# A change to a kernel

A Trainium2 kernel in raw Bass for eight cores. Each change is traced through the code before it is run; then its result is given, and at the end why.

## The inputs

From the reference program:

~~~python
D_MODEL = 1024
BATCH = 1
SEQ = 16384
DEPTH = 1
DEC_BATCH = 128
DEC_SEQ = 1
PAST_LEN = 16384
D_MIX = D_MODEL
D_ATTN = D_MIX // 2
D_POOL = D_MIX - D_ATTN
HEAD_DIM = 64
N_HEADS = D_ATTN // HEAD_DIM
N_KV_HEADS = 2
GROUP = N_HEADS // N_KV_HEADS
D_KV = N_KV_HEADS * HEAD_DIM
WINDOW = 128
BLOCK = 128
POOL_WINDOWS = (2, 4, 8, 16)
N_POOL_GROUPS = len(POOL_WINDOWS)
POOL_GROUP_DIM = D_POOL // N_POOL_GROUPS
POOL_STATE = max(POOL_WINDOWS) - 1
D_IN_PROJ = D_ATTN + 2 * D_KV + D_ATTN + D_POOL + D_POOL
EPS = 1e-6
NEG_INF = -1e30
def setup_inputs(seed: int = 0) -> dict:
    key = jax.random.key(seed)
    ks = jax.random.split(key, 16)
    f32 = jnp.float32
    return {
        "x_prompt": jax.random.normal(ks[0], (BATCH, SEQ, D_MODEL), f32),
        "x_sample": jax.random.normal(ks[1], (DEC_BATCH, DEC_SEQ, D_MODEL), f32),
        "cache_k": jax.random.normal(ks[2], (DEPTH, DEC_BATCH, WINDOW, N_KV_HEADS, HEAD_DIM), f32),
        "cache_v": jax.random.normal(ks[3], (DEPTH, DEC_BATCH, WINDOW, N_KV_HEADS, HEAD_DIM), f32),
        "state_pool": jax.random.normal(ks[4], (DEPTH, DEC_BATCH, POOL_STATE, D_POOL), f32),
        "norm_w": 1.0 + 0.02 * jax.random.normal(ks[5], (DEPTH, D_MODEL), f32),
        "w_in": jax.random.normal(ks[6], (DEPTH, D_MODEL, D_IN_PROJ), f32) * D_MODEL ** -0.5,
        "q_norm_w": 1.0 + 0.02 * jax.random.normal(ks[7], (DEPTH, HEAD_DIM), f32),
        "k_norm_w": 1.0 + 0.02 * jax.random.normal(ks[8], (DEPTH, HEAD_DIM), f32),
        "sinks": 0.5 * jax.random.normal(ks[9], (DEPTH, N_HEADS), f32),
        "w_pool": jax.random.normal(ks[10], (DEPTH, N_POOL_GROUPS, POOL_GROUP_DIM, POOL_GROUP_DIM), f32) * POOL_GROUP_DIM ** -0.5,
        "pool_scale": 1.0 + 0.02 * jax.random.normal(ks[11], (DEPTH, D_POOL), f32),
        "w_out": jax.random.normal(ks[12], (DEPTH, D_MIX, D_MODEL), f32) * D_MIX ** -0.5,
    }
~~~

## The kernel

This version passes the check below. Parts that the changes do not touch are left out, as marked.

~~~python
import numpy as np
from contextlib import ExitStack
import concourse.bass as bass
import concourse.mybir as mybir
from concourse.bass_utils import run_bass_kernel_spmd
F32 = mybir.dt.float32
BF16 = mybir.dt.bfloat16
AF = mybir.ActivationFunctionType
ALU = mybir.AluOpType
AX = mybir.AxisListType
NCORE = 8
DM = 1024
SEQ = 16384
TOK = SEQ // NCORE
TT = 512
NTILE = TOK // TT
NSMP = 128 // NCORE
NCOL = 2304
EPS = 1e-6
POOLW = (2, 4, 8, 16)
C_QW, C_KW, C_PS, C_SK, C_RC, C_DM, NCF, F_ID = 0, 1, 2, 6, 10, 74, 138, 458
NCST1, NCST = NCF + 64, 586
C_ID, C_MP, C_MC, C_MF, C_BLK = 0, 128, 256, 384, 512
K, V, U0, Q0, GA0, GP0 = 0, 1, 2, 6, 10, 14
HALO, SMP = "h", "s"
WIDTH = {HALO: 128, SMP: NSMP, 0: TT, 1: TT, 2: TT, 3: TT}
NORMW = {**WIDTH, SMP: 5 * NSMP}
XBLK = ([(0, b * 128, 128) for b in range(4)] + [(HALO, 0, 128)] + [(1, b * 128, 128) for b in range(4)]
        + [(SMP, 0, NSMP)] + [(t, b * 128, 128) for t in range(2, NTILE) for b in range(4)])
XLAST = {0: 3, HALO: 4, 1: 8, SMP: 9, 2: 13, 3: 17}
XFIRST = {0: 0, 1: 5, 2: 10, 3: 14}
XHALO, XSMP = 4, 9
XBUF = [n for n in range(18) if n not in (XHALO, XSMP)]
NX = len(XBLK)
NBANK = 4
NXB = 4
DENSE = [0, 1, 2, 3]
LAST = NTILE - 1
_CACHE = {}
SMPJ = [K] + list(range(Q0, Q0 + 4)) + list(range(U0, U0 + 4)) + list(range(GA0, GA0 + 8))
SMPV = 18 * NSMP
GATES = list(range(GP0, GP0 + 4)) + list(range(GA0, GA0 + 4))
ENGINES = ("PE", "ACT", "DVE", "POOL", "SP")
TOOK = {"group": 1.43, "nrm": 0.25, "pp": 0.42, "xt": 0.07, "sc": 0.31, "pv": 0.49, "small": 0.5}
LAG = {"z": 0.21, "nrm": 0.69, "ln": 0.02, "nq": 2.08, "pp": 2.83, "pp_out": 0.02, "out": 0.44, "xh": 1.71,
       "xt": 3.28, "xe": 0.1, "sc": 0.47, "mk": 1.43, "ea": 0.02, "el": 1.07, "eb": 2.4, "mix": 2.12}
BLOCKS = {0: (0.27, 4.18, 1.13, 4.54), 1: (0.02, 8.3, 2.69, 6.86), 2: (0.85, 6.62, 3.5, 6.99),
          3: (-0.2, 5.14, 2.66, 4.6)}
ROWS = {0: (0.01, 1.54), HALO: (6.52, -0.44), 1: (44.0, 1.52), SMP: (2.19, 0.42), 2: (3.39, 3.23), 3: (5.46, 9.03)}
WORDER = [0, 3, 4, 5, 6, 2, 1, 8, 7]
LANDED = [2.7, 11.7, 22.5, 26.0, 32.3, 38.9, 40.5, 41.4, 45.4]
X1GATE = [6, 7, 9, 9]
MISC = {"att0": 37.0, "pool0": 45.0, "snk": 14.27, "kt": 12.42, "hist": 17.02, "snu": 24.79, "spl": 29.7,
        "spp": 30.05, "ssc": 24.33, "sgs": 0.42}
START = [(0, K), (0, V), (0, Q0), (0, Q0 + 1), (HALO, K), (HALO, V), (0, Q0 + 2), (0, Q0 + 3), (0, GA0), (0, GA0 + 3),
         (0, GA0 + 1), (0, GA0 + 2), (0, U0), (HALO, U0), (0, U0 + 1), (0, U0 + 2), (0, U0 + 3), (1, V), (1, K),
         (0, GP0 + 1), (0, GP0), (0, GP0 + 2), (0, GP0 + 3), (1, Q0), (1, U0), (1, Q0 + 1), (1, U0 + 1), (1, Q0 + 2),
         (1, U0 + 2), (1, Q0 + 3), (1, U0 + 3), (SMP, K)]
BESIDE = {1: [V, K, None, Q0, None, Q0 + 1, None, U0, None, Q0 + 2, None, U0 + 2, U0 + 3, U0 + 1, None, None, Q0 + 3,
              None],
          2: [K, None, None, None, Q0, U0 + 1, V, Q0 + 1, None, None, U0 + 2, U0, Q0 + 2, None, Q0 + 3, U0 + 3, None,
              None],
          3: [None] * 16}
def is_qk(j):
    return j == K or Q0 <= j < GA0
class Line:
    def __init__(self):
        self.marks = {engine: [] for engine in ENGINES}
        self.now = 0.0
        self.due = []
        self.pool_free = 0.0
        self.banks = [[None, 0.0] for _ in range(NBANK)]
        self.bank_of, self.before = {}, {}
        self.norms = 0
    def on(self, engine, time, *step):
        self.marks[engine].append((time, step))
    def pe(self, took, *step):
        self.on("PE", self.now, *step)
        self.now += took
    def later(self, time, make, *args):
        self.due.append((time, make, args))
        self.due.sort(key=lambda d: d[0])
    def fill(self):
        while self.due and self.due[0][0] <= self.now:
            _, make, args = self.due.pop(0)
            make(self, *args)
    def pass_time(self, until=None):
        nxt = [self.due[0][0]] if self.due else []
        self.now = max(self.now, min(nxt + ([until] if until is not None else [])))
        self.fill()
    def rows_due(self, src):
        return any(make == row_transpose and XBLK[args[0]][0] == src for _, make, args in self.due)
    def arrive(self, time):
        while self.now < time:
            self.pass_time(time)
    def flush(self):
        while self.due:
            self.pass_time()
    def take_bank(self, *label):
        while True:
            free = [b for b in self.banks if b[1] is not None]
            bank = min(free, key=lambda b: b[1]) if free else None
            if bank and bank[1] <= self.now:
                break
            self.pass_time(bank[1] if bank else None)
        self.bank_of[label], self.before[label] = self.banks.index(bank), bank[0]
        bank[0], bank[1] = label, None
    def read_out(self, time, *label):
        self.banks[self.bank_of[label]][1] = time
    def steps(self, engine):
        return [step for _, step in sorted(self.marks[engine], key=lambda m: m[0])]
def norm_matmul(line, src, j):
    line.take_bank("nrm", src, j)
    line.pe(TOOK["nrm"] if src in DENSE else 0.1, "nrm", src, j)
    t = line.now
    line.on("ACT", t + LAG["ln"], "nrm", src, j)
    line.read_out(t + 1.0, "nrm", src, j)
    line.on("DVE", t + LAG["nq"], "nq", src, j)
    line.read_out(t + LAG["nq"] + 0.9, "z", src, j)
    line.norms -= 1
def pool_proj(line, src, g):
    line.take_bank("pp", src, g)
    line.pe(TOOK["pp"] if src in DENSE else 0.1, "pp", src, g)
    line.on("DVE", line.now + LAG["pp_out"], "pp", src, g)
    line.read_out(line.now + LAG["pp_out"] + 0.85, "pp", src, g)
def project(line, src, j):
    half = TOOK["group"] / 2 if src in DENSE else 2.0 if src == SMP else 0.25
    while is_qk(j) and line.norms == 2 or line.rows_due(src):
        line.pass_time()
    line.take_bank("z", src, j)
    line.pe(half, "z1", src, j)
    if src in DENSE:
# ... lines 133 to 139 left out
    else:
        line.read_out(end + LAG["z"] + 0.7, "z", src, j)
    if U0 <= j < Q0 and src in DENSE:
        g = j - U0
        start = max(end + 1.0, line.pool_free)
        line.on("POOL", start, "ps", src, g)
# ... lines 146 to 150 left out
def output(line, src, b, nh):
    line.take_bank("out", src, b, nh)
    line.pe(TOOK["group"] / 2, "out1", src, b, nh)
    line.fill()
    line.pe(TOOK["group"] / 2, "out", src, b, nh)
    line.on("DVE", line.now + LAG["out"], "out", src, b, nh)
    line.read_out(line.now + LAG["out"] + 0.9, "out", src, b, nh)
    if nh == 1:
        line.on("SP", line.now + 1.2, "out", src, b, nh)
    line.fill()
def row_transpose(line, n):
    line.take_bank("xt", n)
    line.pe(TOOK["xt"], "xt", n)
    line.on("DVE", line.now + LAG["xe"], "xe", n)
    line.read_out(line.now + LAG["xe"] + 0.85, "xt", n)
def rows_in(line, n, time):
    line.on("ACT", time, "xs", n)
    line.on("DVE", time + LAG["xh"], "xh", n)
    line.on("SP", time + LAG["xh"] + 1.5, "xh", n)
    line.later(time + LAG["xt"], row_transpose, n)
def scores(line, t, s):
    line.pe(TOOK["sc"], "sc", t, s)
    line.on("ACT", line.now + LAG["sc"], "sc", t, s)
    line.on("DVE", line.now + LAG["mk"], "mk", t, s)
def weighted(line, t, b):
    line.pe(TOOK["pv"], "pv", t, 2 * b)
    line.pe(TOOK["pv"], "pv", t, 2 * b + 1)
    end = line.now
    line.on("DVE", end + LAG["ea"], "ea", t, b)
    line.on("ACT", end + LAG["el"], "el", t, b)
    line.on("DVE", end + LAG["eb"], "eb", t, b)
    line.on("POOL", end + LAG["mix"], "eb", t, b)
def attention_block(line, t, b, base):
    first, every, second, lag = BLOCKS[t]
    time = base + first + every * b
    line.later(time, scores, t, 2 * b)
    line.later(time + second, scores, t, 2 * b + 1)
    line.later(time + lag, weighted, t, b)
def startup(line):
    for n in range(4):
        rows_in(line, n, ROWS[0][0] + ROWS[0][1] * n)
    rows_in(line, XHALO, ROWS[HALO][0])
    for b in range(4):
        attention_block(line, 0, b, MISC["att0"])
    line.pool_free = MISC["pool0"]
    for src, j in START:
        for gi in (1, 2) if (src, j) == (HALO, U0) else () if src == SMP else (j // 2,):
            line.arrive(LANDED[WORDER.index(gi)])
        project(line, src, j)
        if (src, j) == (HALO, U0):
            for i in range(4):
                rows_in(line, XFIRST[1] + i, ROWS[1][0] + ROWS[1][1] * i)
        if (src, j) == (0, GP0 + 3):
            base = line.now
            line.on("SP", base + 1.0, "xr0")
            line.on("SP", base + 12.0, "sld")
            line.on("POOL", max(base + 0.2, line.pool_free), "uh", 1)
            rows_in(line, XSMP, base + ROWS[SMP][0])
            for i in range(4):
                rows_in(line, XFIRST[2] + i, base + ROWS[2][0] + ROWS[2][1] * i)
    line.flush()
def gates(line, t):
    if t == 1:
        line.on("ACT", line.now + MISC["sgs"], "sgs")
    for j in GATES:
        project(line, t, j)
        if t == 2 and j == GP0 + 1:
            sample_merge(line)
        if t == 2 and GA0 <= j < GA0 + 2:
            output(line, SMP, 0, j - GA0)
def attention(line, t):
    nxt, prv, base = t + 1, t - 1, line.now
# ... lines 223 to 227 left out
    for b in range(4):
        attention_block(line, t, b, base)
        if t + 2 < NTILE:
            rows_in(line, XFIRST[t + 2] + b, base + ROWS[3][0] + ROWS[3][1] * b)
    if t == 1:
        sample_in(line, base)
# ... lines 234 to 239 left out
def small(line, kind, *rest):
    line.take_bank(kind, *rest)
    line.pe(TOOK["small"], kind, *rest)
    line.on("DVE", line.now + 0.25, kind, *rest)
    line.on("SP", line.now + 1.2, kind, *rest)
    line.read_out(line.now + 1.1, kind, *rest)
def sample_scores(line, hh):
    line.take_bank("ssc", hh)
    line.pe(0.5, "ssc", hh)
    line.on("ACT", line.now + 0.25, "ssc", hh)
    line.read_out(line.now + 0.9, "ssc", hh)
    line.on("DVE", line.now + 1.0, "ssc", hh)
def sample_merge(line):
    line.take_bank("sden")
    line.take_bank("sx")
    line.pe(2.4, "spv")
    line.on("DVE", line.now + 0.25, "sepi")
    line.read_out(line.now + 1.5, "sden")
    line.read_out(line.now + 1.5, "sx")
def sample_in(line, base):
    line.later(base + MISC["snk"], small, "snk")
    line.later(base + MISC["snu"], small, "snu")
    for a in range(2):
        line.later(base + MISC["kt"] + 3 * a, small, "kt", a)
        line.later(base + MISC["hist"] + 3 * a, small, "hist", a)
    for g in range(4):
        line.on("DVE", base + MISC["spl"] + 0.2 * g, "spl", g)
        line.later(base + MISC["spp"] + g, pool_proj, SMP, g)
    line.later(base + MISC["ssc"], sample_scores, 0)
    line.later(base + MISC["ssc"] + 1, sample_scores, 1)
def make_order():
    line = Line()
    startup(line)
    for t in range(1, NTILE):
        if t == LAST:
            line.on("SP", line.now + 1, "fin_kv")
            line.later(line.now + 5, small, "fin_u")
        gates(line, t)
        attention(line, t)
    return line
# ... lines 280 to 311 left out
class Queue:
    def __init__(self, handle):
        self.h = handle
        self.seen = {}
    def wait_ge(self, sem, value):
        if self.seen.get(id(sem), 0) < value:
            self.seen[id(sem)] = value
            self.h.wait_ge(sem, value)
def build_program():
    nc = bass.Bass("TRN2", target_bir_lowering=False)
    def din(name, shape):
        return nc.dram_tensor(name, list(shape), F32, kind="ExternalInput").ap()
    def dout(name, shape):
        return nc.dram_tensor(name, list(shape), F32, kind="ExternalOutput").ap()
# ... lines 326 to 328 left out
    cv = din("cv", [NSMP, 128, 128])
    sp_in = din("sp", [NSMP, 15, 512])
    w_in = din("w_in", [128, 18, 8, 128])
    w_out = din("w_out", [DM, DM])
    w_pool = din("w_pool", [4, 128, 128])
# ... lines 334 to 345 left out
    C = Counts(orders)
    nrm_list = [("z", s[1], s[2]) for s in orders["PE"] if s[0] == "nrm"]
    nth = C.nth
    N = NSMP
    with ExitStack() as es:
        def sb(name, shape, dt=F32):
            return es.enter_context(nc.sbuf_tensor(name, list(shape), dt))
        def sem(name):
            return es.enter_context(nc.semaphore(name))
        win = sb("win", [128, 18, 8, 128], BF16)
        wout = sb("wout", [128, 8, DM], BF16)
        wpool = sb("wpool", [128, 4, 128], BF16)
# ... lines 358 to 365 left out
        xr = [sb(f"xr{i}", [128, DM]) for i in range(2)]
        hn = [sb(f"hn{i}", [128, DM], BF16) for i in range(2)]
        st = [sb(f"st{i}", [128, 4]) for i in range(NXB)]
        hT = [sb(f"hT{i}", [128, 8, TT], BF16) for i in range(2)]
        hTs = sb("hT2", [128, 8, NSMP], BF16)
        sq = [sb(f"sq{i}", [128, TT], BF16) for i in range(2)]
        lnb = [sb(f"lnb{i}", [128, TT]) for i in range(2)]
        qTn = [sb(f"qTn{i}", [128, 4, TT], BF16) for i in range(2)]
        qTs = sb("qTn2", [128, 4, NSMP], BF16)
        kTn = sb("kTn", [128, 128 + TOK], BF16)
        kTf = sb("kTf", [128, 128])
        Vall = sb("Vall", [128, TOK // 128 + 1, 128], BF16)
        vlf = sb("vlf", [128, 128])
        uT = sb("uT", [128, 4, 16 + TT])
        pta = sb("pta", [128, 16 + TT])
        ptb = sb("ptb", [128, 16 + TT])
        dT = sb("dT", [128, 4, TT], BF16)
        dfix = sb("dfix", [128, 16])
        PT = [sb(f"PT{i}", [128, 2, TT], BF16) for i in range(2)]
        rden = sb("rden", [128, TT])
        mixT = [sb(f"mixT{i}", [128, 8, TT], BF16) for i in range(2)]
        ysb = [sb(f"ysb{i}", [128, DM]) for i in range(2)]
        ckb = sb("ckb", [128, NSMP, 128], BF16)
        cvb = sb("cvb", [128, NSMP, 128], BF16)
        KT = ckb
        spf = sb("spf", [120, 2, 512])
        usf = spf[0:16, 0, :]
        hs = sb("hs", [128, 4, NSMP])
        PTs = sb("PTs", [128, 2, NSMP, 4], BF16)
        pnf = sb("pnf", [16, 2, 4, NSMP])
        pnb = sb("pnb", [16, 2, 4, NSMP], BF16)
        vsf = sb("vsf", [16, 128])
        vsb = sb("vsb", [16, 128], BF16)
        ksf = sb("ksf", [16, 128])
        rdens = sb("rdens", [128, NSMP, 4])
        oTs = sb("oTs", [128, NSMP, 4])
        kTs = sb("kTs", [128, NSMP], BF16)
        kTfs = sb("kTfs", [128, NSMP])
        smp = sb("smp", [128, 12, NSMP])
        uTs, sgas, sgps = smp[:, 0:4, :], smp[:, 4:8, :], smp[:, 8:12, :]
        dTs = sb("dTs", [128, 4, NSMP], BF16)
        mixTs = sb("mixTs", [128, 8, NSMP], BF16)
        B = [es.enter_context(nc.psum_tensor(f"B{i}", [128, 512], F32)) for i in range(4)]
        BS = es.enter_context(nc.psum_tensor("BS", [128, 1024], F32))
        BPV = es.enter_context(nc.psum_tensor("BPV", [128, 512], F32))
        BDEN = es.enter_context(nc.psum_tensor("BDEN", [128, 512], F32))
        cstb = cst[:, NCF:F_ID].bitcast(BF16)
        identb = cstb[:, C_ID:C_ID + 128]
        identf = cst[:, F_ID:F_ID + 128]
        blkb = cstb[:, C_BLK:C_BLK + 128]
        mask_p = cstb[:, C_MP:C_MP + 128]
        mask_f = cstb[:, C_MF:C_MF + 128]
        mask_c = cstb[:, C_MC:C_MC + 128]
        epsc = eps1[:, 0:1]
        nw_row, one_row = sgp[0:1, 0:2, :].rearrange("p g t -> p (g t)"), sgp[0:1, 2, 0:128]
        w_out_v = w_out.rearrange("(m p) c -> p m c", p=128)
        s_cst, s_cst2, s_nw = sem("cst_in"), sem("cst2_in"), sem("nw_in")
        s_xb = [sem(f"xb_in{i}") for i in range(NXB)]
        s_xo = [sem(f"xo_in{i}") for i in range(2)]
        s_xr = [sem(f"xr_in{i}") for i in range(2)]
        s_win = [sem(f"win_in{i}") for i in range(9)]
        s_wout = [sem(f"wout_in{i}") for i in range(8)]
        s_wpool, s_ck, s_cv, s_spf = sem("wpool_in"), sem("ck_in"), sem("cv_in"), sem("spf_in")
        s_y = [sem(f"y_out{i}") for i in range(2)]
        s_misc, s_nps = sem("small_out"), sem("new_pool_row_out")
        s_ones, s_esink = sem("ones_made"), sem("esink_made")
        s_eps, s_nwp, s_nwb = sem("eps_made"), sem("nw_spread"), sem("nwb_made")
        s_ssq, s_slog, s_rstd, s_hn = sem("row_sumsq"), sem("row_log"), sem("row_rstd"), sem("hn_made")
        s_fill, s_act, s_dve = sem("bank_filled"), sem("bank_read_act"), sem("bank_read_dve")
        s_sq, s_rn = sem("sq_made"), sem("qk_rstd_made")
        s_uh, s_psum, s_shift, s_dT, s_fix = (sem("u_head_copied"), sem("pool_sums_made"), sem("pool_shift_step"),
                                              sem("dT_made"), sem("dfix_step"))
        s_sc, s_ex, s_mk, s_pv = sem("scores_filled"), sem("exp_made"), sem("mask_done"), sem("pv_filled")
        s_den, s_rlog, s_rden, s_oT, s_mixa = (sem("den_read"), sem("den_log"), sem("rden_made"), sem("oT_made"),
                                               sem("mix_attn_made"))
        s_smp = sem("smp_copied")
        s_pnb, s_rds, s_sstep, s_dTs, s_mixs = (sem("smp_pnb_made"), sem("smp_rden_step"),
                                                       sem("smp_pool_step"), sem("smp_dT_made"), sem("smp_mix_made"))
        def bank_free(q, label):
            old = line.before[label]
            if old in C.by_act:
                q.wait_ge(s_act, C.by_act[old])
            elif old is not None:
                q.wait_ge(s_dve, C.by_dve[old])
        def bank_of(label):
            return B[line.bank_of[label]]
        def half_bank(label):
            return B[line.bank_of[label]][:].bitcast(BF16)
        def x_slot(n):
            if n in (XHALO, XSMP):
                i = 0 if n == XHALO else 1
                return ysb[i], s_xo[i], 16
            i = XBUF.index(n)
            return xb[i % NXB], s_xb[i % NXB], 16 * (i // NXB + 1)
        def hT_of(src):
            return hTs if src == SMP else hT[1 if src == HALO else src % 2]
        def kcol(t):
            return 128 + t * TT
        block = es.enter_context(nc.Block())
        @block.tensor
        def _(h):
            pe = Queue(h)
            pe.wait_ge(s_nw, 16)
            pe.wait_ge(s_eps, 2)
            h.matmul(BPV[:], one_row, nw_row[:, 0:512], start=True, stop=True).then_inc(s_nwp, 1)
            h.matmul(BDEN[:], one_row, nw_row[:, 512:1024], start=True, stop=True).then_inc(s_nwp, 1)
            pe.wait_ge(s_cst, 16)
            for step in orders["PE"]:
                kind = step[0]
                if kind == "xt":
                    n = step[1]
                    rows = XBLK[n][2]
                    pe.wait_ge(s_hn, nth[("xh", n)])
                    bank_free(pe, step)
                    for k in range(8):
                        ins = h.transpose(half_bank(step)[:, k * 128:k * 128 + rows], hn[n % 2][0:rows, k * 128:(k + 1) * 128],
                                          identb[0:rows, 0:rows])
                    ins.then_inc(s_fill, 1)
                elif kind in ("z1", "z"):
                    src, j = step[1], step[2]
                    T = WIDTH[src]
                    H = hT_of(src)
                    bank = bank_of(("z", src, j))
                    half = 0 if kind == "z1" else 1
                    if (src, j) == (0, V):
                        pe.wait_ge(s_dve, C.by_dve[("xt", XFIRST[0] + 1 + 2 * half)])
                    if kind == "z1":
                        if (src, j) != (0, V):
                            pe.wait_ge(s_dve, C.by_dve[("xt", XLAST[src])])
                        for gi in range(9) if src == SMP else (1, 2) if (src, j) == (HALO, U0) else (j // 2,):
                            pe.wait_ge(s_win[gi], 16)
                        bank_free(pe, ("z", src, j))
                    if src == SMP:
                        for i in range(9 * half, 9 * half + 9):
                            for k in range(8):
                                if i < 17:
                                    h.matmul(bank[:, i * N:(i + 1) * N], win[:, SMPJ[i], k, :], H[:, k, :],
                                             start=(k == 0), stop=(k == 7))
                                else:
                                    ins = h.matmul(bank[0:N, SMPV:SMPV + 128], H[:, k, :], win[:, V, k, :],
                                                   start=(k == 0), stop=(k == 7))
                    elif (src, j) == (HALO, U0):
                        for g in range(2 * half, 2 * half + 2):
                            for k in range(8):
                                ins = h.matmul(bank[:, g * 16:(g + 1) * 16], win[:, U0 + g, k, :], H[:, k, 112:128],
                                               start=(k == 0), stop=(k == 7))
                    elif j == V:
                        nblk = T // 128
                        for bi in range(half * nblk // 2, (half + 1) * nblk // 2):
                            for k in range(8):
                                ins = h.matmul(bank[:, bi * 128:(bi + 1) * 128],
                                               H[:, k, bi * 128:bi * 128 + 128], win[:, j, k, :],
                                               start=(k == 0), stop=(k == 7))
                    else:
                        for k in range(4 * half, 4 * half + 4):
                            ins = h.matmul(bank[:, 0:T], win[:, j, k, :], H[:, k, 0:T],
                                           start=(k == 0), stop=(k == 7))
                    if kind == "z":
                        ins.then_inc(s_fill, 1)
                elif kind == "nrm":
                    src, j = step[1], step[2]
                    T = NORMW[src]
                    pe.wait_ge(s_cst2, 16)
                    pe.wait_ge(s_sq, nth[step])
                    bank_free(pe, step)
                    h.matmul(bank_of(step)[:, 0:T], blkb, sq[(nth[step] - 1) % 2][:, 0:T], start=True, stop=True).then_inc(s_fill, 1)
                elif kind == "pp":
                    src, g = step[1], step[2]
                    T = WIDTH[src]
                    pe.wait_ge(s_wpool, 16)
                    if src == SMP:
                        pe.wait_ge(s_dTs, nth[("spl", g)])
                        D = dTs
                    else:
                        pe.wait_ge(s_dT, nth[("pd", src, g)])
                        D = dT
                    bank_free(pe, step)
                    h.matmul(bank_of(step)[:, 0:T], wpool[:, g, :], D[:, g, 0:T], start=True, stop=True).then_inc(s_fill, 1)
                elif kind == "sc":
                    t, bi, pc, n = step[1], step[2] // 2, step[2] % 2, nth[step]
                    q0, kc = bi * 128, kcol(t) + bi * 128 - 128 + 128 * pc
                    pe.wait_ge(s_dve, C.by_dve[("z", t, K)])
                    pe.wait_ge(s_dve, C.by_dve[("z", t, Q0 + 3)])
                    if n > 1:
                        pe.wait_ge(s_ex, n - 1)
                    for hh in range(2):
                        hp = slice(64 * hh, 64 * hh + 64)
                        ins = h.matmul(BS[:, hh * 512:(hh + 1) * 512].rearrange("p (c q) -> p c q", c=4),
                                       kTn[hp, kc:kc + 128], qTn[t % 2][hp, :, q0:q0 + 128],
                                       start=True, stop=True, tile_position=(64 * hh, 0))
                    ins.then_inc(s_sc, 1)
# ... lines 557 to 575 left out
                elif kind in ("out1", "out"):
                    src, b, nh = step[1], step[2], step[3]
                    mx, rows = (mixTs, N) if src == SMP else (mixT[src % 2], 128)
                    bank = bank_of(("out", src, b, nh))
                    if kind == "out1":
                        if src == SMP:
                            pe.wait_ge(s_mixs, 1)
                        else:
# ... lines 584 to 607 left out
                elif kind == "snk":
                    pe.wait_ge(s_dve, C.by_dve[("z", SMP, K)])
                    bank_free(pe, step)
                    h.transpose(bank_of(step)[0:N, 0:128], kTfs[:, 0:N], identf).then_inc(s_fill, 1)
# ... lines 612 to 617 left out
                elif kind == "ssc":
                    hh = step[1]
                    hp = slice(64 * hh, 64 * hh + 64)
                    pe.wait_ge(s_dve, C.by_dve[("kt", 1)])
                    pe.wait_ge(s_dve, C.by_dve[("z", SMP, K)])
                    bank_free(pe, step)
                    bank = bank_of(step)
# ... lines 625 to 656 left out
                elif kind == "fin_u":
                    pe.wait_ge(s_act, C.by_act[("z", LAST, U0 + 3)])
                    bank_free(pe, step)
                    for g in range(4):
# ... lines 661 to 663 left out
        def _(h):
# ... lines 665 to 672 left out
            for step in orders["ACT"]:
                kind = step[0]
                if kind == "xs":
                    n = step[1]
                    rows = XBLK[n][2]
                    X, H, ST = x_slot(n)[0], hn[n % 2][:], st[n % NXB]
                    act.wait_ge(*x_slot(n)[1:])
                    if n <= 3:
                        H = mixT[1][:, 2 * n:2 * n + 2, :].rearrange("p g t -> p (g t)")
# ... lines 682 to 695 left out
                elif kind == "z":
                    src, j = step[1], step[2]
                    T = WIDTH[src]
                    bank = bank_of(step)
                    act.wait_ge(s_fill, C.filled[step])
                    if is_qk(j):
                        T = NORMW[src]
# ... lines 703 to 705 left out
                        h.activation(out=sq[i % 2][:, 0:T], in_=bank[:, 0:T], func=AF.Square).then_inc(s_sq, 1)
                        if src == SMP:
                            h.activation(out=vsf[:], in_=bank[0:N, SMPV:SMPV + 128], func=AF.Copy)
                            h.activation(out=vsb[:], in_=bank[0:N, SMPV:SMPV + 128], func=AF.Copy)
                            h.activation(out=smp[:], in_=bank[:, 5 * N:17 * N].rearrange("p (j b) -> p j b", b=N),
                                         func=AF.Copy).then_inc(s_smp, 1)
                    elif j == V:
                        vb, nblk = (0, 1) if src == HALO else (1 + src * 4, 4)
                        if src == LAST:
                            h.activation(out=vlf[:], in_=bank[:, 384:512], func=AF.Copy)
                        h.activation(out=Vall[:, vb:vb + nblk, :],
                                     in_=bank[:, 0:T].rearrange("p (b d) -> p b d", b=nblk),
                                     func=AF.Copy).then_inc(s_act, 1)
                    elif src == HALO:
                        h.activation(out=uT[:, :, 0:16], in_=bank[:, 0:64].rearrange("p (g t) -> p g t", g=4),
                                     func=AF.Copy).then_inc(s_act, 1)
                    elif j < Q0:
                        if src > 0:
                            act.wait_ge(s_uh, src)
                            act.wait_ge(s_dT, 4 * src)
                        h.activation(out=uT[:, j - U0, 16:16 + T], in_=bank[:, 0:T], func=AF.Copy).then_inc(s_act, 1)
                    else:
                        if j < GP0:
# ... lines 729 to 739 left out
                elif kind == "nrm":
                    src, j = step[1], step[2]
                    T = NORMW[src]
                    i = nth[step] - 1
                    L = lnb[i % 2]
# ... lines 745 to 773 left out
        def _(h):
# ... lines 775 to 783 left out
            for step in orders["DVE"]:
# ... lines 785 to 800 left out
                elif kind == "nq":
                    src, j = step[1], step[2]
                    T = WIDTH[src]
                    i = nth[("nrm", src, j)] - 1
                    L = lnb[i % 2]
                    bank = bank_of(("z", src, j))
                    dve.wait_ge(s_rn, i + 1)
                    if src == SMP:
                        h.scalar_tensor_tensor(out=kTs[:], in0=bank[:, 0:N], scalar=cst[:, C_KW:C_KW + 1],
                                               in1=L[:, 0:N], op0=ALU.mult, op1=ALU.mult)
# ... lines 811 to 815 left out
                    else:
                        wcol = C_KW if j == K else C_QW
                        k0 = 0 if src == HALO else kcol(src)
                        out = kTn[:, k0:k0 + T] if j == K else qTn[src % 2][:, j - Q0, :]
                        ins = h.scalar_tensor_tensor(out=out, in0=bank[:, 0:T], scalar=cst[:, wcol:wcol + 1],
                                                     in1=L[:, 0:T], op0=ALU.mult, op1=ALU.mult)
# ... lines 822 to 842 left out
                elif kind == "pp":
                    src, g = step[1], step[2]
                    T = WIDTH[src]
                    mx, sg = (mixTs, sgps) if src == SMP else (mixT[src % 2], sgp)
                    dve.wait_ge(s_fill, C.filled[step])
                    if src == SMP:
                        dve.wait_ge(s_smp, 2)
                    else:
# ... lines 851 to 875 left out
                elif kind == "out":
                    src, b, nh = step[1], step[2], step[3]
                    m = C.oblk.index((src, b))
                    rows = N if src == SMP else 128
                    dve.wait_ge(s_fill, C.filled[step])
                    dve.wait_ge(s_xr[m % 2], 16 * (m // 2 + 1))
                    if m >= 2:
                        dve.wait_ge(s_y[m % 2], 16 * (m // 2))
                    h.tensor_tensor(out=ysb[m % 2][0:rows, nh * 512:(nh + 1) * 512], in0=bank_of(step)[0:rows, :],
                                    in1=xr[m % 2][0:rows, nh * 512:(nh + 1) * 512], op=ALU.add).then_inc(s_dve, 1)
                elif kind == "kt":
                    dve.wait_ge(s_fill, C.filled[step])
                    h.tensor_copy(out=KT[:, step[1] * 8:(step[1] + 1) * 8, :],
                                  in_=half_bank(step).rearrange("p (b j) -> p b j", b=8)).then_inc(s_dve, 1)
                elif kind == "hist":
                    dve.wait_ge(s_fill, C.filled[step])
                    a = step[1]
                    for g in range(4):
                        ins = h.tensor_reduce(
                            out=hs[:, g, a * 8:(a + 1) * 8],
                            in_=bank_of(step)[:, g * 128:g * 128 + 120].rearrange("p (b t) -> p b t", t=15)[:, :, 16 - POOLW[g]:15],
                            axis=AX.X, op=ALU.add)
                    ins.then_inc(s_dve, 1)
                elif kind == "snk":
                    dve.wait_ge(s_fill, C.filled[step])
                    h.tensor_copy(out=ksf[:], in_=bank_of(step)[0:N, 0:128]).then_inc(s_dve, 1)
                elif kind == "snu":
                    dve.wait_ge(s_fill, C.filled[step])
                    h.tensor_copy(out=usf, in_=bank_of(step)[0:N, :]).then_inc(s_dve, 1)
                elif kind == "ssc":
                    hh = step[1]
                    dve.wait_ge(s_act, C.by_act[step])
                    h.tensor_tensor(out=pnb[:, hh].rearrange("p c b -> p (c b)"),
                                    in0=pnf[:, hh].rearrange("p c b -> p (c b)"), in1=cst[0:N, C_DM:C_DM + 64],
                                    op=ALU.mult).then_inc(s_pnb, 1)
                elif kind == "sepi":
                    dve.wait_ge(s_fill, C.filled[("sx",)])
                    h.tensor_tensor(out=rdens[:], in0=bank_of(("sden",))[:, 0:64].rearrange("p (b c) -> p b c", b=N),
                                    in1=esink[:].unsqueeze(1).to_broadcast([128, N, 4]), op=ALU.add).then_inc(s_dve, 1)
                    dve.wait_ge(s_dve, C.by_dve[("sden",)])
                    h.reciprocal(out=rdens[:], in_=rdens[:]).then_inc(s_rds, 1)
                    dve.wait_ge(s_rds, 1)
                    h.tensor_tensor(out=oTs[:], in0=bank_of(("sx",))[:, 0:64].rearrange("p (b c) -> p b c", b=N),
                                    in1=rdens[:], op=ALU.mult).then_inc(s_dve, 1)
                    dve.wait_ge(s_dve, C.by_dve[("sx",)])
                    dve.wait_ge(s_smp, 2)
                    h.tensor_tensor(out=mixTs[:, 0:4, 0:N], in0=oTs[:].rearrange("p b c -> p c b"), in1=sgas[:, :, 0:N],
                                    op=ALU.mult).then_inc(s_mixs, 1)
                elif kind == "spl":
                    g = step[1]
                    w_ = POOLW[g]
                    dve.wait_ge(s_dve, C.by_dve[("hist", 1)])
                    dve.wait_ge(s_smp, 1)
                    h.tensor_tensor(out=hs[:, g, :], in0=hs[:, g, :], in1=uTs[:, g, 0:N], op=ALU.add).then_inc(s_sstep, 1)
                    dve.wait_ge(s_sstep, g + 1)
                    h.scalar_tensor_tensor(out=dTs[:, g, 0:N], in0=hs[:, g, :], scalar=1.0 / w_, in1=uTs[:, g, 0:N],
                                           op0=ALU.mult, op1=ALU.subtract).then_inc(s_dTs, 1)
                elif kind == "fin_u":
                    dve.wait_ge(s_fill, C.filled[step])
                    dve.wait_ge(s_nps, 16)
                    h.tensor_copy(out=usf, in_=bank_of(step)[0:16, :]).then_inc(s_dve, 1)
        @block.gpsimd
        def _(h):
            pool = Queue(h)
            h.memset(onesb[:], 1.0).then_inc(s_ones, 1)
            pool.wait_ge(s_xb[2], 16)
            for gi in WORDER:
                h.dma_start(out=win[:, 2 * gi:2 * gi + 2], in_=w_in[:, 2 * gi:2 * gi + 2]).then_inc(s_win[gi], 16)
                if gi == WORDER[6]:
                    h.dma_start(out=wpool[:], in_=w_pool.rearrange("g c d -> c g d")).then_inc(s_wpool, 16)
            shifts = 0
            for step in orders["POOL"]:
                kind = step[0]
                if kind == "uh":
                    t = step[1]
                    pool.wait_ge(s_act, C.by_act[("z", t - 1, U0 + 3)])
                    pool.wait_ge(s_dT, 4 * t)
                    h.tensor_copy(out=uT[:, :, 0:16], in_=uT[:, :, TT:TT + 16]).then_inc(s_uh, 1)
                elif kind == "ps":
                    t, g = step[1], step[2]
                    w_ = POOLW[g]
                    pool.wait_ge(s_act, C.by_act[("z", t, U0 + g)])
                    if t > 0:
                        pool.wait_ge(s_uh, t)
                    else:
                        pool.wait_ge(s_act, C.by_act[("z", HALO, U0)])
                    if nth[step] > 1:
                        pool.wait_ge(s_dT, nth[step] - 1)
                    src_ap, sh, lo = uT[:, g, :], 1, 0
                    for i in range(g + 1):
                        dst = pta if i % 2 == 0 else ptb
                        if i > 0:
                            pool.wait_ge(s_shift, shifts)
                        ins = h.tensor_tensor(out=dst[:, lo + sh:16 + TT], in0=src_ap[:, lo + sh:16 + TT],
                                              in1=src_ap[:, lo:16 + TT - sh], op=ALU.add)
                        if i < g:
                            ins.then_inc(s_shift, 1)
                            shifts += 1
                        src_ap, lo, sh = dst, lo + sh, sh * 2
                    ins.then_inc(s_psum, 1)
                elif kind == "eb":
                    t, b = step[1], step[2]
                    pool.wait_ge(s_oT, nth[step])
                    pool.wait_ge(s_act, C.by_act[("z", t, GA0 + 3)])
                    h.tensor_tensor(out=mixT[t % 2][:, 0:4, b * 128:(b + 1) * 128],
                                    in0=rden[:].rearrange("p (c q) -> p c q", c=4),
                                    in1=sga[:, :, b * 128:(b + 1) * 128], op=ALU.mult).then_inc(s_mixa, 1)
                if step == ("uh", 1):
                    for m in range(8):
                        h.dma_start(out=wout[:, m:m + 1, :], in_=w_out_v[:, m:m + 1, :]).then_inc(s_wout[m], 16)
                    h.dma_start(out=ckb[:], in_=ck.rearrange("b j d -> j b d")).then_inc(s_ck, 16)
                    h.dma_start(out=cvb[:], in_=cv.rearrange("b j d -> j b d")).then_inc(s_cv, 16)
        @block.sync
        def _(h):
            sp = Queue(h)
            def x_rows(n):
                src, col, rows = XBLK[n]
                if src == SMP:
                    return xs_d
                r0 = 0 if src == HALO else 128 + src * TT + col
                return xh[r0:r0 + 128, :]
            def out_rows(m):
                src, b = C.oblk[m]
                if src == SMP:
                    return xs_d, ys_d, N
                r0 = src * TT + b * 128
                return xh[128 + r0:128 + r0 + 128, :], y_d[r0:r0 + 128, :], 128
            nmisc = 0
            for n in (0, 2):
                h.dma_start(out=xb[n][:], in_=x_rows(n)).then_inc(s_xb[n], 16)
            h.dma_start(out=ysb[0][:], in_=x_rows(XHALO)).then_inc(s_xo[0], 16)
            h.dma_start(out=ysb[1][0:N, :], in_=x_rows(XSMP)).then_inc(s_xo[1], 16)
            for step in orders["SP"]:
                kind = step[0]
                if kind == "xh":
                    i = XBUF.index(step[1]) + NXB if step[1] in XBUF else NX
                    if i < len(XBUF):
                        n = XBUF[i]
                        sp.wait_ge(s_hn, step[1] + 1)
                        if n >= XFIRST[1]:
                            sp.wait_ge(s_win[WORDER[X1GATE[min(n - XFIRST[1], 3)] - 1]], 16)
                        h.dma_start(out=x_slot(n)[0][:], in_=x_rows(n)).then_inc(x_slot(n)[1], 16)
                elif kind == "xr0":
                    sp.wait_ge(s_win[WORDER[8]], 16)
                    for m in range(2):
                        h.dma_start(out=xr[m][:], in_=out_rows(m)[0]).then_inc(s_xr[m], 16)
                elif kind == "out" and step[3] == 1:
                    m = C.oblk.index((step[1], step[2]))
                    _, dst, rows = out_rows(m)
                    sp.wait_ge(s_dve, C.by_dve[step])
                    h.dma_start(out=dst, in_=ysb[m % 2][0:rows, :]).then_inc(s_y[m % 2], 16)
                    if m + 2 < len(C.oblk):
                        x_src, _, rows = out_rows(m + 2)
                        h.dma_start(out=xr[m % 2][0:rows, :], in_=x_src).then_inc(s_xr[m % 2], 16)
                elif kind == "sld":
                    sp.wait_ge(s_win[WORDER[8]], 16)
                    h.dma_start(out=spf[:], in_=sp_in.rearrange("(a b) t c -> (b t) a c", a=2)).then_inc(s_spf, 16)
                    h.dma_start(out=nks_d[:, 0:127, :], in_=ck[:, 1:128, :]).then_inc(s_misc, 16)
                    h.dma_start(out=nvs_d[:, 0:127, :], in_=cv[:, 1:128, :]).then_inc(s_misc, 16)
                    h.dma_start(out=nps_d[:, 0:14, :], in_=sp_in[:, 1:15, :]).then_inc(s_misc, 16)
                    nmisc += 3
                elif kind == "snk":
                    sp.wait_ge(s_dve, C.by_dve[step])
                    sp.wait_ge(s_smp, 1)
                    h.dma_start(out=nks_d[:, 127, :], in_=ksf[:]).then_inc(s_misc, 16)
                    h.dma_start(out=nvs_d[:, 127, :], in_=vsf[:]).then_inc(s_misc, 16)
                    nmisc += 2
                elif kind == "snu":
                    sp.wait_ge(s_dve, C.by_dve[step])
                    h.dma_start(out=nps_d[:, 14, :], in_=usf).then_inc(s_nps, 16)
                elif kind == "fin_kv":
                    sp.wait_ge(s_dve, C.by_dve[("z", LAST, K)])
                    sp.wait_ge(s_act, C.by_act[("z", LAST, V)])
                    h.dma_start(out=kl_d, in_=kTf[:]).then_inc(s_misc, 16)
                    h.dma_start(out=vl_d, in_=vlf[:]).then_inc(s_misc, 16)
                    nmisc += 2
                elif kind == "fin_u":
                    sp.wait_ge(s_dve, C.by_dve[step])
                    h.dma_start(out=ul_d, in_=usf).then_inc(s_misc, 16)
                    nmisc += 1
            sp.wait_ge(s_misc, 16 * nmisc)
            sp.wait_ge(s_nps, 16)
            nout = len(C.oblk)
            sp.wait_ge(s_y[0], 16 * ((nout + 1) // 2))
            sp.wait_ge(s_y[1], 16 * (nout // 2))
    return nc
def _col_perm():
    p = list(range(512, 768))
    p += list(range(1280, 1792))
    for c in range(4):
        p += list(range(c * 64, c * 64 + 64)) + list(range((c + 4) * 64, (c + 4) * 64 + 64))
    for c in range(4):
        p += list(range(768 + c * 64, 768 + c * 64 + 64)) + list(range(768 + (c + 4) * 64, 768 + (c + 4) * 64 + 64))
    p += list(range(1792, 2304))
    return np.array(p)
def _row_perm():
    p = []
    for c in range(4):
        p += list(range(c * 64, c * 64 + 64)) + list(range((c + 4) * 64, (c + 4) * 64 + 64))
    p += list(range(512, 1024))
    return np.array(p)
def _consts(core, q_norm_w, k_norm_w, sinks, pool_scale):
    c = np.zeros((128, NCST), np.float32)
    b = np.zeros((128, 640), np.float32)
    j = np.arange(128)[:, None]
    i = np.arange(128)[None, :]
    b[:, C_ID:C_ID + 128] = np.eye(128, dtype=np.float32)
    b[:, C_MC:C_MC + 128] = (j <= i)
    b[:, C_MP:C_MP + 128] = (j >= i)
    b[:, C_MF:C_MF + 128] = 0.0 if core == 0 else (j >= i)
    b[:, C_BLK:C_BLK + 128] = ((j // 64) == (i // 64))
    c[:, NCF:F_ID] = np.ascontiguousarray(b.view(np.uint16)[:, 1::2]).view(np.float32)
    f = c
    f[:, C_QW] = np.tile(q_norm_w, 2)
    f[:, C_KW] = np.tile(k_norm_w, 2)
    f[:, C_PS:C_PS + 4] = pool_scale.reshape(4, 128).T
# ... lines 1092 to 1104 left out
def kernel(x_prompt, x_sample, cache_k, cache_v, state_pool, norm_w, w_in, q_norm_w, k_norm_w, sinks,
# ... lines 1106 to 1111 left out
    sph = f(state_pool)[0]
    w_in_p = np.ascontiguousarray(f(w_in)[0][:, _col_perm()].reshape(8, 128, 18, 128).transpose(1, 2, 0, 3))
    w_out_p = np.ascontiguousarray(f(w_out)[0][_row_perm(), :])
    w_pool_h = f(w_pool)[0]
# ... lines 1116 to 1119 left out
    for c in range(NCORE):
# ... lines 1121 to 1125 left out
        in_maps.append({
# ... lines 1127 to 1129 left out
            "cv": np.ascontiguousarray(cvh[c * NSMP:(c + 1) * NSMP]),
            "sp": np.ascontiguousarray(sph[c * NSMP:(c + 1) * NSMP]),
            "w_in": w_in_p, "w_out": w_out_p, "w_pool": w_pool_h,
            "cst": _consts(c, f(q_norm_w)[0], f(k_norm_w)[0], f(sinks)[0], f(pool_scale)[0]),
            "nw": f(norm_w)[0][None, :],
        })
    res = run_bass_kernel_spmd(nc, in_maps, core_ids=list(range(NCORE)))
    R = res.results
# ... lines 1138 to 1148 left out
~~~

## The check

Each version is built for the chip and then run in the instruction-level simulator with its race detector on. The run must end, and the outputs must be finite and agree with the reference within bounds. A version can fail by a data race, a semaphore race, a deadlock, NaN or inf, wrong values, a read of memory that it has not written, or a refusal by the build. The simulator fills memory that was never written with NaN and refuses most reads of bytes that still belong to an earlier tile.

## Change 1, to the kernel above

~~~diff
--- before.py
+++ after.py
@@ -492,8 +492,10 @@
                     if kind == "z1":
                         if (src, j) != (0, V):
                             pe.wait_ge(s_dve, C.by_dve[("xt", XLAST[src])])
-                        for gi in range(9) if src == SMP else (1, 2) if (src, j) == (HALO, U0) else (j // 2,):
-                            pe.wait_ge(s_win[gi], 16)
+                        for gi in range(9) if src == SMP else (1, 2) if (src, j) == (HALO, U0) else ():
+                            pe.wait_ge(s_win[gi], 32)
+                        if src != SMP:
+                            pe.wait_ge(s_win[j // 2], 16 * (j % 2 + 1))
                         bank_free(pe, ("z", src, j))
                     if src == SMP:
                         for i in range(9 * half, 9 * half + 9):
@@ -940,7 +942,8 @@
             h.memset(onesb[:], 1.0).then_inc(s_ones, 1)
             pool.wait_ge(s_xb[2], 16)
             for gi in WORDER:
-                h.dma_start(out=win[:, 2 * gi:2 * gi + 2], in_=w_in[:, 2 * gi:2 * gi + 2]).then_inc(s_win[gi], 16)
+                for j in (2 * gi, 2 * gi + 1):
+                    h.dma_start(out=win[:, j:j + 1], in_=w_in[:, j:j + 1]).then_inc(s_win[gi], 16)
                 if gi == WORDER[6]:
                     h.dma_start(out=wpool[:], in_=w_pool.rearrange("g c d -> c g d")).then_inc(s_wpool, 16)
             shifts = 0
@@ -1013,10 +1016,10 @@
                         n = XBUF[i]
                         sp.wait_ge(s_hn, step[1] + 1)
                         if n >= XFIRST[1]:
-                            sp.wait_ge(s_win[WORDER[X1GATE[min(n - XFIRST[1], 3)] - 1]], 16)
+                            sp.wait_ge(s_win[WORDER[X1GATE[min(n - XFIRST[1], 3)] - 1]], 32)
                         h.dma_start(out=x_slot(n)[0][:], in_=x_rows(n)).then_inc(x_slot(n)[1], 16)
                 elif kind == "xr0":
-                    sp.wait_ge(s_win[WORDER[8]], 16)
+                    sp.wait_ge(s_win[WORDER[8]], 32)
                     for m in range(2):
                         h.dma_start(out=xr[m][:], in_=out_rows(m)[0]).then_inc(s_xr[m], 16)
                 elif kind == "out" and step[3] == 1:
@@ -1028,7 +1031,7 @@
                         x_src, _, rows = out_rows(m + 2)
                         h.dma_start(out=xr[m % 2][0:rows, :], in_=x_src).then_inc(s_xr[m % 2], 16)
                 elif kind == "sld":
-                    sp.wait_ge(s_win[WORDER[8]], 16)
+                    sp.wait_ge(s_win[WORDER[8]], 32)
                     h.dma_start(out=spf[:], in_=sp_in.rearrange("(a b) t c -> (b t) a c", a=2)).then_inc(s_spf, 16)
                     h.dma_start(out=nks_d[:, 0:127, :], in_=ck[:, 1:128, :]).then_inc(s_misc, 16)
                     h.dma_start(out=nvs_d[:, 0:127, :], in_=cv[:, 1:128, :]).then_inc(s_misc, 16)
~~~

### Trace

1. The diff, hunk by hunk.
 - PE, "z1" branch: SMP waits for nine `s_win` semaphores at 32, and `(HALO, U0)` for `s_win[1]` and `s_win[2]` at 32. Every source except SMP then waits for `s_win[j // 2]` at `16 * (j % 2 + 1)`.
 - Pool: the one load of `win[:, 2*gi:2*gi+2]` per `gi` becomes two loads of `win[:, j:j+1]`, each adding 16 to `s_win[gi]`.
 - SP, "xh": the gate on `s_win[WORDER[...]]` goes from 16 to 32.
 - SP, "xr0": `s_win[WORDER[8]]` goes to 32.
 - SP, "sld": `s_win[WORDER[8]]` goes to 32.
 - No tile, bank or shape other than the DMA slices changes.

2. Legality of the new DMAs. `win` is `[128, 18, 8, 128]` BF16 and `w_in` is F32 of the same shape. `win[:, j:j+1]` is `[128, 1, 8, 128]` on both sides, with the partition in dim 0. The transfer casts, and it stays on `nc.gpsimd`; the Trainium skill's DMA page ties casts to that path. Each half writes 2 KiB per partition and the halves are disjoint. For `gi = 0` they are j = 0 and 1; for `gi = 4`, j = 8 and 9; for `gi = 8`, j = 16 and 17. All 18 blocks are covered once. Descriptor room was checked as a question: 18 loads replace nine for the same bytes, with 128 rows of 4 KiB source each. Nothing printed gives a ring capacity that this would pass, so no refusal follows.

3. Totals. Each `s_win[gi]` starts at 0 and reaches 32. Every wait asks for 16 or 32, so each can be met. The Pool loop has no wait between loads, and its only wait beforehand is the unchanged `pool.wait_ge(s_xb[2], 16)`, whose load is among the first SP DMAs (`for n in (0, 2)`). The loads do not depend on PE, so the new counts create no cycle. The `wpool` load still follows `gi == WORDER[6]`, once, because that `if` is outside the inner loop.

4. SP gates. `X1GATE = [6, 7, 9, 9]` selects `WORDER[5]`, `WORDER[6]`, `WORDER[8]`, that is `gi` 2, 1 and 7. At 32 both halves of such a pair must be complete. "xr0" and "sld" wait for `gi = 7` at 32. These are full totals: no mixture of partial completions reaches 32 before both DMAs finish. They close.

5. PE waits through `Queue`, which drops a wait when a value at least as high was already waited for. Running `START`:
 - `(0, K)`, j = 0: `s_win[0] >= 16`.
 - `(0, V)`, j = 1: `s_win[0] >= 32`.
 - `(0, Q0)`, j = 6: `s_win[3] >= 16`; `(0, Q0+1)`, j = 7: 32.
 - `(HALO, K)` and `(HALO, V)`: dropped, 32 already seen.
 - j = 8: `s_win[4] >= 16`; j = 9: 32.
 - `(0, GA0)`, j = 10: `s_win[5] >= 16`.
 - `(0, GA0+3)`, j = 13: `s_win[6] >= 32`; j = 11: `s_win[5] >= 32`; j = 12: dropped.
 - `(0, U0)`, j = 2: `s_win[1] >= 16`; `(HALO, U0)`: `s_win[1]` and `s_win[2]` at 32, after which its own j = 2 wait at 16 is dropped. It reads `win[:, U0 + g]` for blocks 2 to 5, which are `gi` 1 and 2, so it is covered.
 - j = 15: `s_win[7] >= 32`; j = 14: dropped; j = 16: `s_win[8] >= 16`; j = 17: 32.
 - `(SMP, K)`: all nine at 32, either waited or dropped.
 So waits at 16 are really emitted for `gi` 0, 3, 4, 5, 1 and 8.

6. Does `s_win[0] >= 16` prove that block 0 has landed? The Pool code issues
 `h.dma_start(out=win[:, j:j + 1], ...).then_inc(s_win[gi], 16)`
 for j = 0 and immediately for j = 1, both on `s_win[0]`, with nothing awaited between. The Trainium skill's DMA page says that a DMA's 16 is made of separate +1 writes from the 16 SDMA engines, which finish independently. It states that with two DMAs in flight on one semaphore, a wait for the first one's count can pass on the second one's early increments. An example: engines 0 to 7 have finished both loads, giving 8 + 8 = 16, while engines 8 to 15 still have block 0 to write. The wait passes with half the partitions unwritten.

7. Could something else order the pair? Issue from one Pool queue does not: the same page says completion is not FIFO and nothing orders DMAs across the 16 engines. The earlier PE waits were examined: `s_cst`, `s_nw`, `s_eps`, `s_hn` and `s_dve` for `("xt", XLAST[0])`. None is incremented by a `win` load or made after one. The `LANDED` times only place steps in the static order; they emit no wait. The suspicion stays open and becomes a finding.

8. Is this pattern already harmless elsewhere in the kernel? `s_xb[i]` is reused, but a reload follows `sp.wait_ge(s_hn, step[1] + 1)`, after the earlier rows were consumed. `s_xr[m % 2]` is reloaded after the "out" step that waited for the earlier load. `s_misc` carries several DMAs at once, yet is waited for only at its final total. Thus the printed waits that rely on an intermediate count keep one load in flight per semaphore, and the new pair breaks that shape. This does not excuse the change.

9. Consequence for memory. After the wait, `h.matmul(bank[:, 0:T], win[:, j, k, :], H[:, k, 0:T], ...)` for `(0, K)` reads block 0. If the wait was met by mixed increments, that read is also unordered with the load of block 0, so a stale or unwritten read is possible on some schedules. The defect underneath is the wait itself, at value 16 of a semaphore that two unordered producers raise.

10. Weighing. Shapes, coverage, totals, SP gates and the SMP and HALO waits close. The first fault met is at `(0, K)`: `s_win[0] >= 16` can be met by increments of either load, with both in flight on every build. It recurs for `gi` 3, 4, 5 and 1. A detector of semaphore races should report that ambiguity even if the simulated timing lands block 0 first; a data race on `win` is the second reading, and wrong values or NaN depend on timing. The forecast is a semaphore race. The remaining doubt is whether the detector treats successive loads on one Pool queue as ordered.

Verdict before the run: it fails with a semaphore race (chance of passing: 10 in 100).

### Result

The version failed with a semaphore race.

~~~text
SemaphoreRace: PE (I-88) waits for semaphore $111 win_in0 >= 16, which can be met by Pool (I-3142) (incremented it to 16) and also by Pool (I-3143) (incremented it to 32): on hardware the wait may pass after either.
~~~

## Trying a fix

Steps 6 and 10 found this fault. PE's wait for win_in0 >= 16 is the `(0, K)` wait on `s_win[0]`; Pool I-3142 and I-3143 are the loads of blocks 0 and 1. Each block needs its own semaphore, including the blocks of `gi` 3, 4, 5 and 1.

~~~diff
--- before.py
+++ after.py
@@ -424,5 +424,5 @@
         s_xo = [sem(f"xo_in{i}") for i in range(2)]
         s_xr = [sem(f"xr_in{i}") for i in range(2)]
-        s_win = [sem(f"win_in{i}") for i in range(9)]
+        s_win = [sem(f"win_in{i}") for i in range(18)]
         s_wout = [sem(f"wout_in{i}") for i in range(8)]
         s_wpool, s_ck, s_cv, s_spf = sem("wpool_in"), sem("ck_in"), sem("cv_in"), sem("spf_in")
@@ -493,8 +493,6 @@
                         if (src, j) != (0, V):
                             pe.wait_ge(s_dve, C.by_dve[("xt", XLAST[src])])
-                        for gi in range(9) if src == SMP else (1, 2) if (src, j) == (HALO, U0) else ():
-                            pe.wait_ge(s_win[gi], 32)
-                        if src != SMP:
-                            pe.wait_ge(s_win[j // 2], 16 * (j % 2 + 1))
+                        for jw in range(18) if src == SMP else range(U0, Q0) if (src, j) == (HALO, U0) else (j,):
+                            pe.wait_ge(s_win[jw], 16)
                         bank_free(pe, ("z", src, j))
                     if src == SMP:
@@ -944,5 +942,5 @@
             for gi in WORDER:
                 for j in (2 * gi, 2 * gi + 1):
-                    h.dma_start(out=win[:, j:j + 1], in_=w_in[:, j:j + 1]).then_inc(s_win[gi], 16)
+                    h.dma_start(out=win[:, j:j + 1], in_=w_in[:, j:j + 1]).then_inc(s_win[j], 16)
                 if gi == WORDER[6]:
                     h.dma_start(out=wpool[:], in_=w_pool.rearrange("g c d -> c g d")).then_inc(s_wpool, 16)
@@ -1017,8 +1015,11 @@
                         sp.wait_ge(s_hn, step[1] + 1)
                         if n >= XFIRST[1]:
-                            sp.wait_ge(s_win[WORDER[X1GATE[min(n - XFIRST[1], 3)] - 1]], 32)
+                            gi = WORDER[X1GATE[min(n - XFIRST[1], 3)] - 1]
+                            for jw in (2 * gi, 2 * gi + 1):
+                                sp.wait_ge(s_win[jw], 16)
                         h.dma_start(out=x_slot(n)[0][:], in_=x_rows(n)).then_inc(x_slot(n)[1], 16)
                 elif kind == "xr0":
-                    sp.wait_ge(s_win[WORDER[8]], 32)
+                    for jw in (2 * WORDER[8], 2 * WORDER[8] + 1):
+                        sp.wait_ge(s_win[jw], 16)
                     for m in range(2):
                         h.dma_start(out=xr[m][:], in_=out_rows(m)[0]).then_inc(s_xr[m], 16)
@@ -1032,5 +1033,6 @@
                         h.dma_start(out=xr[m % 2][0:rows, :], in_=x_src).then_inc(s_xr[m % 2], 16)
                 elif kind == "sld":
-                    sp.wait_ge(s_win[WORDER[8]], 32)
+                    for jw in (2 * WORDER[8], 2 * WORDER[8] + 1):
+                        sp.wait_ge(s_win[jw], 16)
                     h.dma_start(out=spf[:], in_=sp_in.rearrange("(a b) t c -> (b t) a c", a=2)).then_inc(s_spf, 16)
                     h.dma_start(out=nks_d[:, 0:127, :], in_=ck[:, 1:128, :]).then_inc(s_misc, 16)
~~~

Each `s_win[j]` has one load, so 16 is its full total and no second producer can meet the wait. PE waits for exactly the blocks it reads: one, blocks 2 to 5, or all 18. SP waits for both halves of a pair. Nine more semaphores bring the printed count to 79, below the 256 on the core, of which some are reserved. The remaining risk is a left-out line that indexes `s_win` by pair. Chance of passing: 93 in 100.

The patched version passed the check.

The run confirms that the patched version ends clean in this check; it was not run on a chip. The patch cures the fault and gives up no load or overlap; its cost is nine more semaphores. "Each block needs its own semaphore" is too wide: `gi` 2, 6 and 7 are only waited for at the full 32 in the failing version. The SP hunks were not tested alone. No other printed wait needs mending.

## Why change 1 failed

A wait for one load's count on a semaphore does not prove that the load has landed when a second load on that semaphore can be in flight with it; the Trainium skill's page on DMA gives this rule. Before the change, one load per `s_win[gi]` made 16 the full total.

A chip would be exposed too: that page records stale partitions on trn2 from this pattern. This kernel on a chip: not run.

The trace in hindsight. The forecast was right. Step 6 decided it, with step 7 ruling out any other order for the pair. Step 3's "reaches 32", step 5's waits at 16 for `gi` 0, 3, 4, 5, 1 and 8, and step 6's 8 + 8 = 16 recount correctly. The result settles step 10's doubt whether successive loads on one Pool queue count as ordered only for a wait on the semaphore that both raise: there they do not. Step 2 asked about descriptor room and expected no refusal; the patched version's same 18 loads bear that out for this check only.

To carry over. When one DMA load is split into several on the same semaphore, check every wait for less than the full total: with the loads in flight together, an intermediate count does not say which one landed, so give each load its own semaphore, wait for the total, or order the later load after that wait or after the first load's completion.
